# A change to a kernel

A Trainium2 kernel in raw Bass for eight cores. Each change is traced through the code before it is run; then its result is given, and at the end why.

## The inputs

From the reference program:

~~~python
D_MODEL = 2048
BATCH = 8
SEQ = 2048
DEPTH = 1
GRID_W = 64
Q_BLOCK = 128
A_HEADS = 8
A_HEAD_DIM = 64
A_V_DIM = 2 * A_HEAD_DIM
A_WIDTH = A_HEADS * A_V_DIM
B_HEADS = 8
B_KV_HEADS = 2
B_GROUP = B_HEADS // B_KV_HEADS
B_HEAD_DIM = 128
B_WIDTH = B_HEADS * B_HEAD_DIM
ROPE_SECTION = B_HEAD_DIM // 2
ROPE_THETA = 10000.0
N_BRANCHES = 2
IN_SIZES = (
    A_HEADS * 2 * A_HEAD_DIM,
    A_HEADS * 2 * A_HEAD_DIM,
    A_WIDTH,
    A_WIDTH,
    B_HEADS * B_HEAD_DIM,
    B_KV_HEADS * B_HEAD_DIM,
    B_KV_HEADS * B_HEAD_DIM,
    B_WIDTH,
    N_BRANCHES * D_MODEL,
)
IN_COLS = sum(IN_SIZES)
NORM_EPS = 1e-6
def setup_inputs(seed: int = 0) -> dict:
    key = jax.random.key(seed)
    ks = jax.random.split(key, 16)
    f32 = jnp.float32
    def gain(k, n):
        return (jnp.ones((DEPTH, n), f32) + 0.01 * jax.random.normal(k, (DEPTH, n), f32))
    return {
        "x": jax.random.normal(ks[0], (BATCH, SEQ, D_MODEL), f32),
        "norm_g": gain(ks[1], D_MODEL),
        "w_in": jax.random.normal(ks[2], (DEPTH, D_MODEL, IN_COLS), f32) * D_MODEL ** -0.5,
        "a_lambda_q1": 0.1 * jax.random.normal(ks[3], (DEPTH, A_HEAD_DIM), f32),
        "a_lambda_k1": 0.1 * jax.random.normal(ks[4], (DEPTH, A_HEAD_DIM), f32),
        "a_lambda_q2": 0.1 * jax.random.normal(ks[5], (DEPTH, A_HEAD_DIM), f32),
        "a_lambda_k2": 0.1 * jax.random.normal(ks[6], (DEPTH, A_HEAD_DIM), f32),
        "a_subln_g": gain(ks[7], A_V_DIM),
        "b_qnorm_g": gain(ks[8], B_HEAD_DIM),
        "b_knorm_g": gain(ks[9], B_HEAD_DIM),
        "w_proj_a": jax.random.normal(ks[10], (DEPTH, A_WIDTH, D_MODEL), f32) * A_WIDTH ** -0.5,
        "w_proj_b": jax.random.normal(ks[11], (DEPTH, B_WIDTH, D_MODEL), f32) * B_WIDTH ** -0.5,
        "w_out": jax.random.normal(ks[12], (DEPTH, D_MODEL, D_MODEL), f32) * D_MODEL ** -0.5,
        "final_g": jnp.ones((D_MODEL,), f32) + 0.01 * jax.random.normal(ks[13], (D_MODEL,), f32),
    }
~~~

## The kernel

This version passes the check below. Parts that the changes do not touch are left out, as marked.

~~~python
import math
from contextlib import ExitStack
import numpy as np
import concourse.bass as bass
import concourse.mybir as mybir
from concourse.bass_utils import run_bass_kernel_spmd
F32 = mybir.dt.float32
BF16 = mybir.dt.bfloat16
U8 = mybir.dt.uint8
AF = mybir.ActivationFunctionType
ALU = mybir.AluOpType
AX = mybir.AxisListType
S = 2048
D = 2048
KC = 16
NB = 16
BS = 512
# ... lines 18 to 20 left out
GRID_W = 64
NROW = BS // GRID_W
LAM_INIT = 0.8 - 0.6 * math.exp(0.0)
# ... lines 24 to 35 stand in the diff
    def __init__(self, sems, known):
        self.sems = sems
        self.total = {}
        self.value = {}
        self.known = known
    def up(self, name, key, by=1):
        self.total[name] = self.total.get(name, 0) + by
        self.value[(name, key)] = self.total[name]
        return self.sems[name], by
    def of(self, name, key):
        return self.sems[name], (self.known[(name, key)] if self.known else 1)
class Eng:
    def __init__(self, eng):
        self.eng = eng
        self.seen = {}
    def wait_ge(self, sem, value):
        if self.seen.get(id(sem), 0) < value:
            self.seen[id(sem)] = value
            self.eng.wait_ge(sem, value)
def fill_order():
    out = []
    for h in range(8):
        k, q = ("k", "q") if h < 7 else ("kB", "qB")
# ... lines 59 to 67 stand in the diff
        row = [("qB", h, 2), ("pv", J - 2), ("gB", h, 0), ("pv", J - 1), ("qB", h, 3), ("pv", J), ("gB", h, 1),
               ("pv", J + 1), ("qB", h + 1, 0), ("pv", J + 2), ("gB", h, 2), ("pv", J + 3), ("qB", h + 1, 1),
               ("pv", J + 4), ("gB", h, 3), ("pv", J + 5)]
        if h == 0:
            row[3], row[4] = row[4], row[3]
        if h in (1, 2):
            row.insert(3, ("kB", 1, 2 * h - 2))
            row.insert(8, ("kB", 1, 2 * h - 1))
        out.append([x for x in row if x[0] != "qB" or x[1] < 8])
    return [[x for x in row if x] for row in out]
T_EXP, T_MM = 1.22, 0.2157
T_ACT = {"g": 1.86, "gB": 1.86, "kB": 0.6, "qB": 0.6, "n": 0.8, "r": 1.25}
# ... lines 80 to 85 stand in the diff
    order = fill_order()
    for hh, head in enumerate(order):
        branch, h = ("A", hh) if hh < 8 else ("B", hh - 8)
        units = 64 if branch == "A" else 32
# ... lines 90 to 96 stand in the diff
        for u in range(units):
            i = len(rows)
# ... lines 99 to 105 stand in the diff
                                       hh < 7 and (u == units - 1 or pe + T_MM / 2 < total_pe * act / total_act)):
                x, k = steps[at]
                pe += width(x) * T_MM
# ... lines 109 to 111 left out
                else:
                    mine.append((x, k, k + 1))
# ... lines 114 to 119 left out
            assert at == len(steps) or u < units - 1
            parts.append(mine)
    return rows, parts, done, aux
ROWS, PARTS, DONE, AUX = rows_of_program()
NR = len(ROWS)
DONE_ROW = {x: i for i, names in enumerate(DONE) for x in names}
def tile_of(i):
    br, h, u = ROWS[i]
    if br == "A":
        return h * 16 + u // 4, u // 2 % 2, u % 2
    return 128 + h * 16 + u // 2, 0, u % 2
def last_row(T):
    return T * 4 + 3 if T < 128 else 512 + (T - 128) * 2 + 1
def stage0_order():
    out = []
    for nb in range(NB):
        out += [("v0", nb), ("vb", nb)]
        if nb >= 4:
            out.append(("v1", nb - 4))
        if nb in (7, 9, 11, 15):
            out.append(("k", 0, (7, 9, 11, 15).index(nb)))
        if nb in (8, 10, 12):
            out.append(("q", 0, (8, 10, 12).index(nb)))
    return out + [("v1", nb) for nb in range(12, 16)]
def place_banks():
    bank, before = {}, {}
    last = {4: None, 5: None, 6: None}
    free = {4: 0.0, 5: 0.0, 6: 0.0}
# ... lines 148 to 165 stand in the diff
    sq = rs = e = None
    kp, n = {0: None, 1: None}, 0
    for i in range(NR):
        for x in DONE[i]:
            if x[0] == "pv" and x[1] < 64:
                SQ_BEFORE[("n", x[1])], sq = sq, ("n", x[1])
            elif x[0] in ("kB", "qB"):
                SQ_BEFORE[("r", x)], sq = sq, ("r", x)
                s, n = (n % 2, n + 1) if i >= 544 else (0, 0)
                KP_SLOT[x], KP_BEFORE[x], kp[s] = s, kp[s], x
                assert KP_BEFORE[x] is None or i - DONE_ROW[KP_BEFORE[x]] >= AUX_LAG + 2
            elif x[0] in ("g", "gB"):
                E_BEFORE[x], e = e, x
        for a in AUX[i]:
            if a[0] == "n" or a[1][0] == "kB":
# ... lines 181 to 188 left out
    for half in range(2):
# ... lines 190 to 192 left out
WORDER = weight_order()
WSLOT = {k: i % NW for i, k in enumerate(WORDER)}
N_RING = len([k for k in WORDER if k[0] not in ("ga", "gb", "yz")])
def program(nc, known):
    def din(name, shape):
        return nc.dram_tensor(name, list(shape), F32, kind="ExternalInput").ap()
# ... lines 199 to 208 left out
    cid_d = din("cident", [128, 512])
# ... lines 210 to 216 left out
    up, of = C.up, C.of
    def sb(name, cols, dt=BF16):
        return nc.alloc_sbuf_tensor(name, [128, cols], dt).ap()
    U = [sb("u0", KC * 1024), sb("u1", KC * 1024)]
    U3 = [u.rearrange("p (k s) -> p k s", k=KC) for u in U]
    VR = sb("vr", 9 * 2048)
# ... lines 223 to 233 left out
    CID = sb("cid", 512)
    PCOL = sb("pcol_s", 3, F32)
    ROPE = sb("rope", 256, F32)
    SMALL = sb("small", 64, F32)
    SSQ = sb("ssq", 64, F32)
    ident, ones, swapm, dcorr = (CID[:, i * 128:(i + 1) * 128] for i in range(4))
# ... lines 240 to 244 left out
    SUMS, RCP = SMALL[:, 8:10], SMALL[:, 10:12]
    def asum(T, m, half):
        c = 16 + 4 * (T % 4) + 2 * m + half
        return SMALL[:, c:c + 1]
    def rq(h, t, n=1):
        c = 32 + 16 * (h % 2) + t
        return SMALL[:, c:c + n]
    KX = [[KXR[:, (2 * b + m) * 2048:(2 * b + m + 1) * 2048] for m in range(2)] for b in range(2)]
    QX = [QXR[:, m * 2048:(m + 1) * 2048] for m in range(2)]
    P1 = [P1S[:, i * 2048:(i + 1) * 2048] for i in range(3)]
    P2 = [P2R[:, i * 2048:(i + 1) * 2048] for i in range(2)]
    SG = [P1S[:, 6144 + i * BS:6144 + (i + 1) * BS] for i in range(4)]
    WT = [WTR[:, i * 4096:(i + 1) * 4096].rearrange("p (k q) -> p k q", k=NB) for i in range(3)]
    EM = TMP[:, 0:2048].bitcast(F32)
    RA = TMP[:, 2048:4096].bitcast(F32)
    SQ = TMP[:, 4096:5120].bitcast(BF16)
    RS = TMP[:, 5120:7168].bitcast(F32)
# ... lines 262 to 264 left out
    kT = [KX[0][0], VR[:, 8 * 2048:9 * 2048]]
    WKB1 = P2[0].rearrange("p (k c) -> p k c", k=KC)
    oag = [VR[:, h * 2048:(h + 1) * 2048] for h in range(8)]
    obg = [KX[0][1], KX[1][0], KX[1][1], QX[1], KX[0][0], VB[:, 0:2048], P2[0], P2[1]]
# ... lines 269 to 274 stand in the diff
    WV = [[w.rearrange("p (k c) -> p k c", k=8) for w in ws] for ws in WV]
    WVB = TMP[:, 0:8192].bitcast(BF16).rearrange("p (k c) -> p k c", k=KC)
    mT0 = [WTR[:, c * 1024:(c + 1) * 1024] for c in range(12)] + [P1S[:, c * 1024:(c + 1) * 1024] for c in range(4)]
    sa = [TMP[:, i * 4096:i * 4096 + 2048].bitcast(F32) for i in range(2)]
    sbt = [TMP[:, i * 4096 + 2048:i * 4096 + 4096].bitcast(F32) for i in range(2)]
    WO = [[P1[2], P1S[:, 6144:8192], QX[0], VB[:, 2048:4096]],
          [VR[:, i * 2048:(i + 1) * 2048] for i in range(4)],
          [VR[:, i * 2048:(i + 1) * 2048] for i in range(4, 8)],
# ... lines 283 to 287 left out
    JK = VR[:, 8 * 2048:8 * 2048 + BS]
    PSA = nc.alloc_psum_tensor("psA", [128, 2048], F32).ap()
    PSB = nc.alloc_psum_tensor("psB", [128, 2048], F32).ap()
# ... lines 291 to 296 stand in the diff
        t0 = ts * 128 % 1024
        return (mT0[kc] if ts < 8 else U3[0][:, kc, :])[:, t0:t0 + 128]
    OUT = [(ts, ob) for ob in range(4) for ts in range(LEAD)] + [(ts, ob) for ts in range(LEAD, NB) for ob in range(4)]
    def tensor_program(eng):
        pe = Eng(eng)
        def wait_bank(x):
            b = BEFORE[x]
            if b is None:
                return
            if b[0] in ("v0", "vb"):
                pe.wait_ge(*of("ve", b))
            elif b[0] == "v1":
                pe.wait_ge(*of("vd", b))
            elif b[0] in ("k", "q"):
                pe.wait_ge(*of("kv", b))
            elif b[0] in ("g", "gB"):
                pe.wait_ge(*of("sg", b))
            elif b[0] in ("kB", "qB"):
# ... lines 315 to 320 stand in the diff
                pe.wait_ge(*of("sw", b[1]))
        def project(x, lo, hi):
            key = (x[0], x[1])
            if lo == 0:
                wait_bank(x)
                if key == ("kB", 1):
                    pe.wait_ge(*of("dwx", 0))
                else:
                    pe.wait_ge(*of("dw%d" % WSLOT[key], key))
            w = WKB1 if key == ("kB", 1) else W4[:, WSLOT[key]]
            for kc in range(lo, hi):
                r = eng.matmul(PS[BANK[x]][:, :], lhsT=w[:, kc, :], rhs=u_tokens(kc, x[2] * BS, BS),
# ... lines 333 to 350 stand in the diff
                v = VR4[:, J // 8 + 1, kb, :] if J < 64 else VB4[:, (J - 64) // 32, kb, :]
# ... lines 352 to 358 stand in the diff
            elif x[0] == "vb":
                pe.wait_ge(*of("dvb", 0))
                values(x, lambda kc: WVB[:, kc, :], 256)
            elif x[0] == "v1":
# ... lines 363 to 370 stand in the diff
        pe.wait_ge(*of("dcid", 0))
        def scores_a(i):
            T, m, half = tile_of(i)
            h, t = T // 16, T % 16
            if i >= 2:
                pe.wait_ge(*of("ex", i - 2))
            if h:
                pe.wait_ge(*of("dk1", (1, 32)))
            pe.wait_ge(*of("kv", ("k", h, 3)))
            pe.wait_ge(*of("kv", ("q", h, t // 4)))
# ... lines 381 to 396 left out
        def scores_b(i):
            T, m, half = tile_of(i)
            h, t = (T - 128) // 16, T % 16
            gk = h // 4
            pe.wait_ge(*of("ex", i - 2))
            pe.wait_ge(*of("ro", ("kB", gk, 3)))
            pe.wait_ge(*of("ro", ("qB", h, t // 4)))
# ... lines 404 to 407 left out
        def sums(kind, x):
            wait_bank((kind, x))
            if kind == "n":
                pe.wait_ge(*of("qd", x))
                eng.matmul(PS[BANK[("n", x)]][:, 0:256], lhsT=ones, rhs=SQ[:, 0:256], start=True, stop=True).then_inc(*up("nr", ("n", x)))
            else:
                pe.wait_ge(*of("sq", x))
                if x[0] == "qB":
                    for j in range(4):
                        eng.matmul(PS[BANK[("r", x)]][:, j:j + 1], lhsT=SQ[:, j * 128:(j + 1) * 128], rhs=ones[:, 0:1],
                                   start=True, stop=True)
                else:
                    eng.matmul(PS[BANK[("r", x)]][:, :], lhsT=ones, rhs=SQ, start=True, stop=True)
# ... lines 421 to 426 stand in the diff
            else:
                scores_b(i)
            for x, lo, hi in PARTS[i]:
                if x[0] == "pv":
                    weights_by_values(x[1], lo, hi)
                else:
# ... lines 433 to 438 stand in the diff
            key = (x, half, c)
            if n >= 2:
                pe.wait_ge(*of("gt", (n - 2, x)))
            pe.wait_ge(*of("dw%d" % WSLOT[key], key))
            for kc in range(KC):
                r = eng.matmul(PS[j][:, :], lhsT=W4[:, WSLOT[key], kc, :], rhs=u_tokens(kc, half * 1024 + tb * BS, BS),
                               start=(kc == 0), stop=(kc == KC - 1))
            r.then_inc(*up("pj", (x, n)))
        def branch(n, x):
            half, c, tb = n // 32, n // 2 % 16, n % 2
            j = (0 if n % 2 else 4) + (2 if x == "y" else 3)
            key = ("yz", half, c)
            src, k0 = (oag, 0) if x == "y" else (obg, 8)
            t0 = half * 1024 + tb * BS
            if n >= 2:
                pe.wait_ge(*of("mm", (n - 2, x)))
            if x == "y":
                pe.wait_ge(*of("ep", 63))
            else:
                pe.wait_ge(*of("oc", 127))
            pe.wait_ge(*of("dw%d" % WSLOT[key], key))
            for kc in range(8):
                r = eng.matmul(PS[j][:, :], lhsT=W4[:, WSLOT[key], k0 + kc, :], rhs=src[kc][:, t0:t0 + BS],
                               start=(kc == 0), stop=(kc == 7))
            r.then_inc(*up("pj", (x, n)))
        for j in (4, 5, 6):
            b = BANK_LAST[j]
            if b[0] in ("g", "gB"):
                pe.wait_ge(*of("sg", b))
            elif b[0] in ("n", "r"):
# ... lines 469 to 480 stand in the diff
        for n in range(64):
            if n >= 2:
# ... lines 483 to 486 left out
        for g, (ts, ob) in enumerate(OUT):
            if g < 8:
                pe.wait_ge(*of("mg", 62 + g // 4))
                pe.wait_ge(*of("gt", (62 + g // 4, "gb")))
            else:
                pe.wait_ge(*of("ad", g - 8))
            pe.wait_ge(*of("dwo%d" % ob, 3 if ob == 0 else 0))
            if ts >= 8:
                pe.wait_ge(*of("mg", 63))
# ... lines 496 to 499 left out
    def scalar_program(eng):
        act = Eng(eng)
        act.wait_ge(*of("sm", "prod"))
        eng.activation(out=ev, in_=prod, func=AF.Exp).then_inc(*up("nm", "ev"))
        def norm_x(nb):
            ss, ln, rr = (SSQ[:, k * NB + nb:k * NB + nb + 1] for k in range(3))
# ... lines 506 to 519 stand in the diff
            eng.activation(out=VR4[:, 1:5, nb, :], in_=PS[BANK[("v0", nb)]].rearrange("p (s d) -> p s d", s=4),
                           func=AF.Copy).then_inc(*up("ve", ("v0", nb)))
            act.wait_ge(*of("pj", ("vb", nb)))
            eng.activation(out=VB4[:, :, nb, :], in_=PS[BANK[("vb", nb)]][:, 0:256].rearrange("p (s d) -> p s d", s=2),
                           func=AF.Copy).then_inc(*up("ve", ("vb", nb)))
        def exp_row(i):
            T, m, half = tile_of(i)
            act.wait_ge(*of("sc", i))
            if T >= 128:
                dst, scale = P1[T % 3], rq((T - 128) // 16, T % 16)
                act.wait_ge(*of("rs", ("r", ("qB", (T - 128) // 16, T % 16 // 4))))
# ... lines 531 to 540 stand in the diff
                           accum_out=asum(T, m, half)).then_inc(*up("ex", i))
        def silu_exp(x):
            act.wait_ge(*of("pj", x))
            if E_BEFORE[x] is not None:
                act.wait_ge(*of("sg", E_BEFORE[x]))
            eng.activation(out=EM, in_=PS[BANK[x]][:, :], func=AF.Exp, scale=-1.0).then_inc(*up("em", (x, 0)))
# ... lines 547 to 549 left out
            eng.activation(out=EM, in_=EM, func=AF.Exp, scale=-1.0).then_inc(*up("em", x))
        def square(x):
            act.wait_ge(*of("pj", x))
            act.wait_ge(*of("kp", x))
            if SQ_BEFORE[("r", x)] is not None:
                act.wait_ge(*of("nr", SQ_BEFORE[("r", x)]))
            eng.activation(out=SQ, in_=PS[BANK[x]][:, :], func=AF.Square).then_inc(*up("sq", x))
        def rsqrt_queries(x):
            r4 = rq(x[1], 4 * x[2], 4)
            act.wait_ge(*of("nr", ("r", x)))
            eng.activation(out=r4, in_=PS[BANK[("r", x)]][:, 0:4], func=AF.Ln, bias=128 * EPS).then_inc(*up("ln", ("r", x)))
            act.wait_ge(*of("ln", ("r", x)))
            eng.activation(out=r4, in_=r4, func=AF.Exp, scale=-0.5).then_inc(*up("rs", ("r", x)))
# ... lines 563 to 599 left out
        for g, (ts, ob) in enumerate(OUT):
# ... lines 601 to 607 left out
            eng.activation(out=JK, in_=t[:, ob * BS:(ob + 1) * BS], func=AF.Square, accum_out=ss4[:, ob:ob + 1]).then_inc(*up("fn", g))
            if ob == 3:
                ss, ln, rr = (SSQ[:, 32 + 3 * (ts % 8) + k:33 + 3 * (ts % 8) + k] for k in range(3))
                if ts >= 8:
                    act.wait_ge(*of("rd", ts - 8))
                act.wait_ge(*of("fn", g))
                eng.activation(out=JK[:, 0:4], in_=ss4, func=AF.Copy, accum_out=ss).then_inc(*up("fn", ("ss", ts)))
                act.wait_ge(*of("fn", ("ss", ts)))
                eng.activation(out=ln, in_=ss, func=AF.Ln, scale=1.0 / D, bias=EPS).then_inc(*up("fn", ("ln", ts)))
                act.wait_ge(*of("fn", ("ln", ts)))
                eng.activation(out=rr, in_=ln, func=AF.Exp, scale=-0.5).then_inc(*up("fn", ("rr", ts)))
    def vector_program(eng):
# ... lines 620 to 622 left out
        eng.tensor_tensor(out=LPROD, in0=LAMV[:, 0:128], in1=LAMV[:, 128:256], op=ALU.mult).then_inc(*up("sm", "lprod"))
        dve.wait_ge(*of("sm", "lprod"))
        eng.reduce_sum(out=prod, in_=LPROD.rearrange("p (a b) -> p a b", a=2), axis=AX.X).then_inc(*up("sm", "prod"))
        dve.wait_ge(*of("nm", "ev"))
        eng.tensor_tensor(out=lam, in0=SMALL[:, 2:3], in1=SMALL[:, 3:4], op=ALU.subtract).then_inc(*up("sm", "lam"))
        dve.wait_ge(*of("sm", "lam"))
        eng.tensor_scalar(out=neglam, in0=lam, scalar1=LAM_INIT, scalar2=-1.0, op0=ALU.add, op1=ALU.mult).then_inc(*up("sm", "neglam"))
        eng.tensor_scalar(out=sub08, in0=sub_col, scalar1=1.0 - LAM_INIT, scalar2=None, op0=ALU.mult).then_inc(*up("sm", "sub08"))
        def scale_x(nb):
            dve.wait_ge(*of("dng", 0))
# ... lines 633 to 639 stand in the diff
            dve.wait_ge(*of("pj", ("v1", nb)))
            eng.tensor_copy(out=VR4[:, 5:9, nb, :],
                            in_=PS[BANK[("v1", nb)]].rearrange("p (s d) -> p s d", s=4)).then_inc(*up("vd", ("v1", nb)))
        def keys_out(x):
            _, h, tb = x
# ... lines 645 to 649 left out
            r.then_inc(*up("kv", x))
        def queries_out(x):
            _, h, tb = x
            dve.wait_ge(*of("pj", x))
            if h:
                dve.wait_ge(*of("sc", last_row((h - 1) * 16 + 4 * tb + 3)))
            for m in range(2):
# ... lines 657 to 665 stand in the diff
                values_out(nb - 4)
            if nb in (7, 9, 11, 15):
                keys_out(("k", 0, (7, 9, 11, 15).index(nb)))
            if nb in (8, 10, 12):
                queries_out(("q", 0, (8, 10, 12).index(nb)))
        for nb in range(12, 16):
            values_out(nb)
        dve.wait_ge(*of("sm", "sub08"))
        def normalise_a(T):
# ... lines 675 to 677 left out
            dve.wait_ge(*of("ex", i))
            eng.tensor_tensor(out=SUMS, in0=s4[:, :, 0], in1=s4[:, :, 1], op=ALU.add).then_inc(*up("ns", (T, 0)))
            dve.wait_ge(*of("ns", (T, 0)))
            eng.reciprocal(out=RCP, in_=SUMS).then_inc(*up("ns", (T, 1)))
            dve.wait_ge(*of("ns", (T, 1)))
            eng.tensor_scalar(out=P2[T % 2], in0=P2[T % 2], scalar1=RCP[:, 1:2], scalar2=neglam, op0=ALU.mult,
                              op1=ALU.mult).then_inc(*up("ns", (T, 2)))
            eng.tensor_scalar(out=P1[T % 3], in0=P1[T % 3], scalar1=RCP[:, 0:1], scalar2=None, op0=ALU.mult).then_inc(*up("ns", (T, 3)))
            dve.wait_ge(*of("ns", (T, 3)))
            eng.tensor_tensor(out=P1[T % 3], in0=P1[T % 3], in1=P2[T % 2], op=ALU.add).then_inc(*up("wn", T))
        def normalise_b(T):
            i = last_row(T)
            a0 = 16 + 4 * (T % 4)
            dve.wait_ge(*of("ex", i))
            eng.tensor_tensor(out=SUMS[:, 0:1], in0=SMALL[:, a0:a0 + 1], in1=SMALL[:, a0 + 1:a0 + 2], op=ALU.add).then_inc(*up("ns", (T, 0)))
            dve.wait_ge(*of("ns", (T, 0)))
            eng.reciprocal(out=RCP[:, 0:1], in_=SUMS[:, 0:1]).then_inc(*up("ns", (T, 1)))
            dve.wait_ge(*of("ns", (T, 1)))
            eng.tensor_scalar(out=P1[T % 3], in0=P1[T % 3], scalar1=RCP[:, 0:1], scalar2=None, op0=ALU.mult).then_inc(*up("wn", T))
        def output_a(J):
            b = SQ_BEFORE[("n", J)]
            dve.wait_ge(*of("pv", J))
            if J:
                dve.wait_ge(*of("ep", J - 1))
            eng.tensor_copy(out=OT, in_=PS[7][:, 0:256]).then_inc(*up("oc", J))
            dve.wait_ge(*of("oc", J))
            if b is not None:
                dve.wait_ge(*of("nr", b))
            eng.tensor_tensor(out=SQ[:, 0:256], in0=OT, in1=OT, op=ALU.mult).then_inc(*up("qd", J))
        def output_a2(J):
            h, j = J // 8, J % 8
            dve.wait_ge(*of("rs", ("n", J)))
            dve.wait_ge(*of("sg", ("g", h, j // 2)))
            dve.wait_ge(*of("oc", J))
            eng.tensor_tensor(out=OT, in0=OT, in1=RS[:, 0:256], op=ALU.mult).then_inc(*up("rp", ("A", J)))
            dve.wait_ge(*of("rp", ("A", J)))
            eng.scalar_tensor_tensor(out=oag[h][:, j * 256:(j + 1) * 256], in0=OT, scalar=sub08,
                                     in1=SG[j // 2][:, j % 2 * 256:j % 2 * 256 + 256], op0=ALU.mult,
                                     op1=ALU.mult).then_inc(*up("ep", J))
        def output_b(J):
            h, j = (J - 64) // 8, J % 8
            dve.wait_ge(*of("pv", J))
# ... lines 720 to 725 stand in the diff
        def gain_times(x):
            dve.wait_ge(*of("pj", x))
            if KP_BEFORE[x] is not None:
                dve.wait_ge(*of("nr", ("r", KP_BEFORE[x])))
            eng.tensor_scalar(out=KP[KP_SLOT[x]], in0=PS[BANK[x]][:, :], scalar1=gains[x[0]], scalar2=None, op0=ALU.mult).then_inc(*up("kp", x))
        def rope(x):
            kind, h, tb = x
            dst = kT[h] if kind == "kB" else qT
# ... lines 734 to 737 left out
            dve.wait_ge(*of("kp", x))
            for half in range(2):
# ... lines 740 to 746 left out
                eng.tensor_tensor(out=ps[p_, :].rearrange("p (a b) -> p a b", b=64),
                                  in0=ps[p_, :].rearrange("p (a b) -> p a b", b=64), in1=st,
                                  op=ALU.mult).then_inc(*up("rp", (x, 1 + 2 * half)))
                eng.tensor_tensor(out=RA[p_, :].rearrange("p (a b) -> p a b", b=64),
                                  in0=KP[KP_SLOT[x]][p_, :].rearrange("p (a b) -> p a b", b=64), in1=ct,
                                  op=ALU.mult).then_inc(*up("rp", (x, 2 + 2 * half)))
            dve.wait_ge(*of("rp", (x, 4)))
            if kind == "qB":
                dve.wait_ge(*of("sc", last_row((112 if h == 0 else 128 + (h - 1) * 16) + 4 * tb + 3)))
                eng.tensor_tensor(out=dst[:, tb * BS:(tb + 1) * BS], in0=RA, in1=ps, op=ALU.add).then_inc(*up("ro", x))
                return
            eng.tensor_tensor(out=RA, in0=RA, in1=ps, op=ALU.add).then_inc(*up("sw", x))
            dve.wait_ge(*of("sw", x))
# ... lines 760 to 762 left out
            eng.tensor_tensor(out=dst[:, tb * BS:(tb + 1) * BS], in0=RA, in1=RS, op=ALU.mult).then_inc(*up("ro", x))
        def first_after(i):
            for x in DONE[i]:
                if x[0] == "k":
                    keys_out(x)
                elif x[0] == "q":
                    queries_out(x)
                elif x[0] in ("kB", "qB"):
                    gain_times(x)
                elif x[0] == "pv" and x[1] < 64:
# ... lines 773 to 778 stand in the diff
                    silu_end(x)
            for kind, x in AUX[i]:
                if kind == "n":
                    output_a2(x)
                else:
                    rope(x)
        for i in range(NR):
            if i >= 2:
                then_after(i - 2)
            if i >= 1:
                first_after(i - 1)
            T = tile_of(i)[0]
            if i == last_row(T):
                if T < 128:
                    normalise_a(T)
                else:
                    normalise_b(T)
        then_after(NR - 2)
# ... lines 797 to 802 stand in the diff
            j = 0 if n % 2 else 4
            dve.wait_ge(*of("gt", (n, "ga")))
            dve.wait_ge(*of("pj", ("y", n)))
            eng.tensor_tensor(out=sa[n % 2], in0=PS[j + 2][:, :], in1=sa[n % 2], op=ALU.mult).then_inc(*up("mm", (n, "y")))
            dve.wait_ge(*of("gt", (n, "gb")))
            dve.wait_ge(*of("pj", ("z", n)))
            eng.tensor_tensor(out=sbt[n % 2], in0=PS[j + 3][:, :], in1=sbt[n % 2], op=ALU.mult).then_inc(*up("mm", (n, "z")))
            dve.wait_ge(*of("mm", (n, "z")))
            dst = (mT0[c] if half == 0 else U3[0][:, c, :])[:, tb * BS:(tb + 1) * BS]
            eng.tensor_tensor(out=dst, in0=sa[n % 2], in1=sbt[n % 2], op=ALU.add).then_inc(*up("mg", n))
        def finish_tile(ts):
# ... lines 814 to 817 left out
            for half in range(2):
                c_ = slice(half * 1024, half * 1024 + 1024)
                r = eng.scalar_tensor_tensor(out=t[:, c_], in0=t[:, c_], scalar=rr, in1=FG[:, c_], op0=ALU.mult, op1=ALU.mult)
                r.then_inc(*up("rd", (ts, 0) if half == 0 else ts))
        for g, (ts, ob) in enumerate(OUT):
# ... lines 823 to 825 left out
            eng.tensor_tensor(out=t[:, ob * BS:(ob + 1) * BS], in0=PS[(g + 4) % 8][:, :], in1=t[:, ob * BS:(ob + 1) * BS],
                              op=ALU.add).then_inc(*up("ad", g))
# ... lines 828 to 830 left out
    def gpsimd_program(eng):
        pool = Eng(eng)
        def ring(i):
            key = WORDER[i]
            slot = i % NW
            if i in (2, 3):
                pool.wait_ge(*of("pj", ("v0", NB - 1)))
# ... lines 838 to 845 left out
            elif key[0] in ("ga", "gb"):
                src = win_d[CHUNK[key[0]] + key[2]]
            else:
                src = win_d[CHUNK[key[0]] + key[1]]
            eng.dma_start(out=WR[:, slot * 2048:(slot + 1) * 2048], in_=src).then_inc(*up("dw%d" % slot, key, 16))
        def values_weights(hf, q):
            src = wv_d[hf][:, q * 2048:(q + 1) * 2048].rearrange("p (k c) -> p k c", k=4)
            eng.dma_start(out=WV[hf][q // 2][:, q % 2 * 4:q % 2 * 4 + 4, :], in_=src).then_inc(*up("dv%d" % hf, q, 16))
# ... lines 854 to 859 stand in the diff
        for q in range(4):
            pool.wait_ge(*of("xb", q))
            values_weights(1, q)
        pool.wait_ge(*of("xb", 4))
# ... lines 864 to 870 stand in the diff
        pool.wait_ge(*of("mz", ("k", 1)))
        for m in range(2):
            positions(QX[m], qaug_d, "daug", ("q", m))
# ... lines 874 to 876 left out
        pool.wait_ge(*of("pj", ("v1", NB - 1)))
        for m in range(2):
            eng.memset(KX[1][m][64:128, :], 0.0).then_inc(*up("mz", ("k1", m)))
        pool.wait_ge(*of("mz", ("k1", 1)))
        for m in range(2):
            positions(KX[1][m], kaug_d, "dk1", m)
        for i in range(4, len(WORDER)):
            ring(i)
            if WORDER[i] == ("gB", 0):
                pool.wait_ge(*of("wn", 127))
                eng.dma_start(out=P2[0], in_=win_d[CHUNK["kB"] + 1]).then_inc(*up("dwx", 0, 16))
# ... lines 888 to 892 left out
        eng.dma_start(out=VR[:, 0:8192], in_=wout_d[1]).then_inc(*up("dwo1", 0, 16))
        eng.dma_start(out=VR[:, 8192:16384], in_=wout_d[2]).then_inc(*up("dwo2", 0, 16))
        eng.dma_start(out=KXR, in_=wout_d[3]).then_inc(*up("dwo3", 0, 16))
    def sync_program(eng):
        sp = Eng(eng)
        eng.dma_start(out=PCOL[:, :], in_=pcol_d[:, :]).then_inc(*up("dc0", 0, 16))
        eng.dma_start(out=LAMV, in_=lamv_d[:, :]).then_inc(*up("dc1", 0, 16))
        eng.dma_start(out=xs[0], in_=x_d[0:128, :]).then_inc(*up("dx0", 0, 16))
        eng.dma_start(out=NG, in_=ng_d[:, :]).then_inc(*up("dng", 0, 16))
# ... lines 902 to 920 stand in the diff
        for ts in range(4):
            x_tile(ts)
        sp.wait_ge(*of("pj", ("z", 63)))
        for ts in range(4, NX):
            x_tile(ts)
        sp.wait_ge(*of("mg", 63))
        eng.dma_start(out=FG, in_=fg_d[:, :]).then_inc(*up("dfg", 0, 16))
        for ts in range(NB):
            rows_ = slice(ts * 128, (ts + 1) * 128)
            if ts == NB - 1:
                sp.wait_ge(*of("rd", (ts, 0)))
                eng.dma_start(out=out_d[rows_, 0:1024], in_=xh[ts % NX][:, 0:1024]).then_inc(*up("do%d" % (ts % NX), (ts, 0), 16))
                sp.wait_ge(*of("rd", ts))
                eng.dma_start(out=out_d[rows_, 1024:2048], in_=xh[ts % NX][:, 1024:2048]).then_inc(*up("dlast", 0, 16))
                continue
            sp.wait_ge(*of("rd", ts))
            eng.dma_start(out=out_d[rows_, :], in_=xh[ts % NX]).then_inc(*up("do%d" % (ts % NX), ts, 16))
            if ts + NX < NB:
                sp.wait_ge(*of("do%d" % (ts % NX), ts))
                x_tile(ts + NX)
        for ts in range(NB - NX, NB - 1):
            sp.wait_ge(*of("do%d" % (ts % NX), ts))
        sp.wait_ge(*of("do%d" % ((NB - 1) % NX), (NB - 1, 0)))
        sp.wait_ge(*of("dlast", 0))
# ... lines 945 to 958 left out
def make_consts(S):
    ident = np.eye(128, dtype=np.float32)
# ... lines 961 to 973 left out
    rows = np.arange(32, dtype=np.float32)
# ... lines 975 to 1024 left out
def kernel(x, norm_g, w_in, a_lambda_q1, a_lambda_k1, a_lambda_q2, a_lambda_k2, a_subln_g, b_qnorm_g,
           b_knorm_g, w_proj_a, w_proj_b, w_out, final_g):
    x = np.asarray(x)
    B, S, _ = x.shape
# ... lines 1029 to 1036 left out
~~~

## The check

Each version is built for the chip and then run in the instruction-level simulator with its race detector on. The run must end, and the outputs must be finite and agree with the reference within bounds. A version can fail by a data race, a semaphore race, a deadlock, NaN or inf, wrong values, a read of memory that it has not written, or a refusal by the build. The simulator fills memory that was never written with NaN and refuses most reads of bytes that still belong to an earlier tile.

## Change 1, to the kernel above

~~~diff
--- before.py
+++ after.py
@@ -24,12 +24,13 @@
 NW = 4
 NX = 7
 LEAD = 7
+T_TR = 0.63
 CHUNK = {"q": 0, "k": 8, "g": 16, "qB": 24, "kB": 32, "gB": 34, "ga": 42, "gb": 58}
 SEMS = ("pj", "sc", "pv", "nr", "ot",
         "nm", "ve", "ex", "em", "sq", "ln", "rs", "gt", "fn",
-        "sm", "xb", "vd", "kv", "ns", "wn", "sg", "oc", "qd", "ep", "kp", "rp", "sw", "ro", "mm", "mg", "ad", "rd", "mz",
+        "sm", "xb", "vd", "kv", "ns", "wn", "sg", "oc", "qd", "ep", "kp", "rp", "sw", "ro", "mm", "mg", "ad", "rd", "mz", "xt", "ud", "ua",
         "dc0", "dc1", "dng", "drope", "dcid", "dv0", "dv1", "dvb", "daug", "dk1", "dwx", "dfg", "dlast",
-        "dt0", "dt1", "dt2") \
+        "tr", "tv") \
     + tuple(f"dw{i}" for i in range(NW)) + tuple(f"dx{i}" for i in range(NX)) + tuple(f"do{i}" for i in range(NX)) \
     + tuple(f"dwo{i}" for i in range(4))
 class Counts:
@@ -59,9 +60,11 @@
         n = h + 1 if h < 7 else 0
         prev = [("pv", 8 * (h - 1) + j) if h else None for j in (6, 7)]
         pv = [("pv", 8 * h + j) for j in range(6)]
-        row = [("q", h, 3), prev[0], (k, n, 0), prev[1], ("g", h, 0), (k, n, 1), pv[0], (k, n, 2), pv[1],
-                    ("g", h, 1), pv[2], (k, n, 3), pv[3], (q, n, 0), ("g", h, 2), pv[4], (q, n, 1), pv[5],
-                    (q, n, 2), ("g", h, 3)]
+        late = [(q, n, 0), pv[3]] if h < 7 else [pv[3], (q, n, 0)]
+        last = [(q, n, 2), pv[5]] if h < 7 else [pv[5], (q, n, 2)]
+        row = [("q", h, 3), prev[0], (k, n, 0), ("g", h, 0), prev[1], (k, n, 1), pv[0], (k, n, 2), pv[1],
+                    ("g", h, 1), pv[2], (k, n, 3), *late, ("g", h, 2), pv[4], (q, n, 1),
+                    *last, ("g", h, 3)]
         out.append([x for x in row if x != ("qB", 0, 2)])
     for h in range(8):
         J = 64 + 8 * h
@@ -80,6 +83,12 @@
 AUX_LAG = 3
 def width(x):
     return 0.5 if x[0] == "pv" else 1.0
+def turn_row(T, c):
+    return 4 * T + 7 + c if T < 128 else 512 + 2 * (T - 128) + 4 + c
+TURN = [[] for _ in range(768 + 12)]
+for T_ in range(256):
+    for c_ in range(2):
+        TURN[turn_row(T_, c_)].append((T_, c_))
 def rows_of_program():
     rows, parts = [], []
     done, aux = [[] for _ in range(768 + 12)], [[] for _ in range(768 + 12)]
@@ -90,7 +99,7 @@
         steps = [(x, k) for x in head for k in range(16)]
         total_act = units * T_EXP + sum(T_ACT.get(x[0], T_ACT["n"] if x[0] == "pv" and x[1] < 64 else 0.0)
                                         + (T_ACT["r"] if x[0] in ("kB", "qB") else 0.0) for x in head)
-        total_pe = units * 2 * T_MM + sum(width(x) * T_MM for x, k in steps)
+        total_pe = units * 2 * T_MM + T_TR * sum(len(TURN[len(rows) + u]) for u in range(units)) + sum(width(x) * T_MM for x, k in steps)
         quarters = [(n, k) for n, x in enumerate(head) for k in ((8, 16) if x[0] == "pv" else (4, 8, 12, 16))]
         act = pe = 0.0
         at = 0
@@ -99,7 +108,7 @@
             rows.append((branch, h, u))
             act += T_EXP + sum(T_ACT.get(x[0], 0.0) for x in (done[i - 1] if i else []))
             act += sum(T_ACT[a[0]] for a in (aux[i - 1] if i else []))
-            pe += 2 * T_MM
+            pe += 2 * T_MM + T_TR * len(TURN[i])
             mine = []
             goal = (u + 1) * len(quarters) // units
             while at < len(steps) and (at < 16 * quarters[goal - 1][0] + quarters[goal - 1][1] if goal and hh >= 7 else
@@ -148,18 +157,25 @@
     for n, x in enumerate(stage0_order()):
         b = 4 + n % 3
         bank[x], before[x], last[b] = b, last[b], x
-    def take(x, until):
-        b = min(free, key=lambda j: (free[j], j))
+    def take(x, until, row):
+        closed = [j for j in free if not (last[j] in DONE_ROW and DONE_ROW[last[j]] > row)]
+        b = min(closed, key=lambda j: (free[j], j))
         bank[x], before[x], last[b], free[b] = b, last[b], x, until
     for i in range(NR):
         for x, lo, hi in PARTS[i]:
             if x[0] != "pv" and lo == 0:
-                take(x, DONE_ROW[x] + (3.0 if x[0][0] == "g" else 2.0))
+                take(x, DONE_ROW[x] + (3.0 if x[0][0] == "g" else 2.0), i)
         for kind, x in AUX[i]:
-            take((kind, x), i + (1.3 if kind == "r" and x[0] == "qB" else 1.7))
+            take((kind, x), i + (1.3 if kind == "r" and x[0] == "qB" else 1.7), i)
             if kind == "r":
-                take(("w", x), i + 3.2)
+                take(("w", x), i + 3.2, i)
+        for T, c in TURN[i]:
+            take(("t", T, c), i + 1.2, i)
     return bank, before, last
+for i_ in range(NR):
+    for x_, lo_, hi_ in PARTS[i_]:
+        if x_[0] == "pv" and lo_ == 0:
+            assert turn_row(2 * x_[1] + 1, 1) < i_
 BANK, BEFORE, BANK_LAST = place_banks()
 SQ_BEFORE, RS_BEFORE, E_BEFORE, KP_BEFORE, KP_SLOT = {}, {}, {}, {}, {}
 def chain_uses():
@@ -269,6 +285,7 @@
     xs = [WTR[:, i * 4096:(i + 1) * 4096].bitcast(F32) for i in range(2)]
     xb = P1[0:2]
     NG = P2R.bitcast(F32)
+    JX = VR[:, 0:2048]
     LAMV = ROPE
     LPROD = TMP[:, 8192:8704].bitcast(F32)
     WV = [[WR[:, 4096:8192], P1S[:, 4096:8192]], [KXR[:, 4096:8192], WTR[:, 8192:12288]]]
@@ -291,6 +308,8 @@
     PS = [(PSA if j < 4 else PSB)[:, (j % 4) * 512:(j % 4 + 1) * 512] for j in range(8)]
     def pair(i):
         return PSA[:, (i % 2) * 1024:(i % 2 + 1) * 1024]
+    def turn_bank(T, c):
+        return PS[2 * (T - 254) + c if T >= 254 else BANK[("t", T, c)]][:, :].bitcast(BF16)
     def u_tokens(kc, t0, n):
         return U3[t0 // 1024][:, kc, t0 % 1024:t0 % 1024 + n]
     def m_of(ts, kc):
@@ -315,6 +334,8 @@
                 pe.wait_ge(*of("sq", b))
             elif b[0] in ("n", "r"):
                 pe.wait_ge(*of("ln", b))
+            elif b[0] == "t":
+                pe.wait_ge(*of("tv", b))
             elif b[1][0] == "qB":
                 pe.wait_ge(*of("ro", b[1]))
             else:
@@ -333,18 +354,32 @@
                                start=(kc == 0), stop=(kc == KC - 1))
             if hi == KC:
                 r.then_inc(*up("pj", x))
+        def wait_tile(nb):
+            pe.wait_ge(*of("ud", nb))
+            pe.wait_ge(*of("ua", nb))
+        def transposes(nb):
+            pe.wait_ge(*of("dcid", 0))
+            pe.wait_ge(*of("xb", nb))
+            if nb >= 2:
+                pe.wait_ge(*of("ud", nb - 2))
+                pe.wait_ge(*of("ua", nb - 2))
+            for kc in range(KC):
+                bank = PS[2 * (nb % 2) + kc // 8][:, :].bitcast(BF16)
+                r = eng.transpose(bank[:, kc % 8 * 128:(kc % 8 + 1) * 128], xb[nb % 2][:, kc * 128:(kc + 1) * 128], ident)
+                if kc % 8 == 7:
+                    r.then_inc(*up("xt", (nb, kc // 8)))
         def values(x, w, n):
             wait_bank(x)
             nb = x[1]
-            pe.wait_ge(*of("dt%d" % (nb % 2), ("x", nb)))
+            wait_tile(nb)
             for kc in range(KC):
                 r = eng.matmul(PS[BANK[x]][:, 0:n], lhsT=u_tokens(kc, nb * 128, 128), rhs=w(kc),
                                start=(kc == 0), stop=(kc == KC - 1))
             r.then_inc(*up("pj", x))
         def weights_by_values(J, lo, hi):
             if lo == 0:
-                pe.wait_ge(*of("dt%d" % (2 * J % 3), 2 * J))
-                pe.wait_ge(*of("dt%d" % ((2 * J + 1) % 3), 2 * J + 1))
+                pe.wait_ge(*of("tv", ("t", 2 * J, 1)))
+                pe.wait_ge(*of("tv", ("t", 2 * J + 1, 1)))
                 if J:
                     pe.wait_ge(*of("oc", J - 1))
             for kb in range(lo, hi):
@@ -352,7 +387,10 @@
                 r = eng.matmul(PS[7][:, 0:256], lhsT=v, rhs=WT[J % 3][:, kb, :], start=(kb == 0), stop=(kb == NB - 1))
             if hi == NB:
                 r.then_inc(*up("pv", J))
+        transposes(0)
         for x in stage0_order():
+            if x[0] == "v0" and x[1] + 1 < NB:
+                transposes(x[1] + 1)
             if x[0] == "v0":
                 pe.wait_ge(*of("dv0", 3))
                 values(x, lambda kc: WV[0][kc // 8][:, kc % 8, :], 512)
@@ -363,8 +401,8 @@
                 pe.wait_ge(*of("dv1", 3))
                 values(x, lambda kc: WV[1][kc // 8][:, kc % 8, :], 512)
             else:
-                pe.wait_ge(*of("dt0", ("x", 4 * x[2] + 2)))
-                pe.wait_ge(*of("dt1", ("x", 4 * x[2] + 3)))
+                wait_tile(4 * x[2] + 2)
+                wait_tile(4 * x[2] + 3)
                 project(x, 0, KC)
         pe.wait_ge(*of("nm", (NB - 1, 0)))
         pe.wait_ge(*of("daug", (("k", 1), 32)))
@@ -421,6 +459,15 @@
                 wait_bank(("w", x))
                 pe.wait_ge(*of("kp", x))
                 eng.matmul(PS[BANK[("w", x)]][:, :], lhsT=swapm, rhs=KP[KP_SLOT[x]], start=True, stop=True).then_inc(*up("nr", ("r", x)))
+        def turn(T, c):
+            x = ("t", T, c)
+            if T < 254:
+                wait_bank(x)
+            pe.wait_ge(*of("wn", T))
+            for k in range(8):
+                kb = 8 * c + k
+                r = eng.transpose(turn_bank(T, c)[:, k * 128:(k + 1) * 128], P1[T % 3][:, kb * 128:(kb + 1) * 128], ident)
+            r.then_inc(*up("tr", x))
         for i in range(NR):
             if i < 512:
                 scores_a(i)
@@ -433,6 +480,8 @@
                     project(x, lo, hi)
             for kind, x in AUX[i]:
                 sums(kind, x)
+            for T, c in TURN[i]:
+                turn(T, c)
         def gate(n, x):
             half, c, tb = n // 32, n // 2 % 16, n % 2
             j = (0 if n % 2 else 4) + (x == "gb")
@@ -469,12 +518,20 @@
                 pe.wait_ge(*of("ln", b))
             elif b[0] == "w":
                 pe.wait_ge(*of("ro", b[1]))
+            elif b[0] == "t":
+                pe.wait_ge(*of("tv", b))
             else:
                 pe.wait_ge(*of("sq", b))
         gate(0, "ga")
         weights_by_values(126, 0, NB)
+        pe.wait_ge(*of("ex", NR - 2))
+        turn(254, 0)
+        turn(254, 1)
         gate(0, "gb")
         pe.wait_ge(*of("ex", NR - 1))
+        turn(255, 0)
+        turn(255, 1)
+        pe.wait_ge(*of("tv", ("t", 254, 1)))
         gate(1, "ga")
         weights_by_values(127, 0, NB)
         gate(1, "gb")
@@ -506,14 +563,21 @@
             act.wait_ge(*of("dx%d" % (nb % 2), nb))
             if nb:
                 act.wait_ge(*of("nm", (nb - 1, 0)))
-            eng.activation(out=PSA, in_=xs[nb % 2], func=AF.Square, accum_out=ss).then_inc(*up("nm", (nb, 0)))
+            eng.activation(out=JX, in_=xs[nb % 2], func=AF.Square, accum_out=ss).then_inc(*up("nm", (nb, 0)))
             act.wait_ge(*of("nm", (nb, 0)))
             eng.activation(out=ln, in_=ss, func=AF.Ln, scale=1.0 / D, bias=EPS).then_inc(*up("nm", (nb, 1)))
             act.wait_ge(*of("nm", (nb, 1)))
             eng.activation(out=rr, in_=ln, func=AF.Exp, scale=-0.5).then_inc(*up("nm", (nb, 2)))
+        def half_out(nb):
+            act.wait_ge(*of("xt", (nb, 1)))
+            eng.activation(out=U3[nb // 8][:, 8:16, nb % 8 * 128:(nb % 8 + 1) * 128], in_=PS[2 * (nb % 2) + 1][:, :].bitcast(BF16).rearrange(
+                "p (k s) -> p k s", k=8), func=AF.Copy).then_inc(*up("ua", nb))
         norm_x(0)
+        half_out(0)
         norm_x(1)
         for nb in range(NB):
+            if nb + 1 < NB:
+                half_out(nb + 1)
             if nb + 2 < NB:
                 norm_x(nb + 2)
             act.wait_ge(*of("pj", ("v0", nb)))
@@ -531,10 +595,9 @@
             else:
                 dst, scale = (P2[T % 2] if m else P1[T % 3]), float(2.0 ** (-(T // 16 + 1)))
             if m == 0 and half == 0 and T >= 3:
-                act.wait_ge(*of("dt%d" % (T % 3), T - 3))
+                act.wait_ge(*of("tr", ("t", T - 3, 1)))
             if m == 0 and half == 0 and T < 3:
-                act.wait_ge(*of("dt0", ("x", 14)))
-                act.wait_ge(*of("dt1", ("x", 15)))
+                act.wait_ge(*of("xt", (NB - 1, 1)))
             if m == 1 and half == 0 and T >= 2:
                 act.wait_ge(*of("wn", T - 2))
             eng.activation(out=dst[:, half * 1024:(half + 1) * 1024], in_=pair(i), func=AF.Exp, scale=scale,
@@ -633,7 +696,7 @@
             dve.wait_ge(*of("dx%d" % (nb % 2), nb))
             dve.wait_ge(*of("nm", (nb, 2)))
             if nb >= 2:
-                dve.wait_ge(*of("dt%d" % (nb % 2), ("x", nb - 2)))
+                dve.wait_ge(*of("xt", (nb - 2, 1)))
             eng.scalar_tensor_tensor(out=xb[nb % 2], in0=xs[nb % 2], scalar=SSQ[:, 2 * NB + nb:2 * NB + nb + 1], in1=NG,
                                      op0=ALU.mult, op1=ALU.mult).then_inc(*up("xb", nb))
         def values_out(nb):
@@ -657,9 +720,16 @@
                 r = eng.tensor_scalar(out=QX[m][0:64, tb * BS:(tb + 1) * BS], in0=PS[BANK[x]][64 * m:64 * m + 64, :],
                                       scalar1=float(2.0 ** (h - 2)), scalar2=None, op0=ALU.mult)
             r.then_inc(*up("kv", x))
+        def half_out(nb):
+            dve.wait_ge(*of("xt", (nb, 0)))
+            eng.tensor_copy(out=U3[nb // 8][:, 0:8, nb % 8 * 128:(nb % 8 + 1) * 128], in_=PS[2 * (nb % 2)][:, :].bitcast(BF16).rearrange(
+                "p (k s) -> p k s", k=8)).then_inc(*up("ud", nb))
         scale_x(0)
+        half_out(0)
         scale_x(1)
         for nb in range(NB):
+            if nb + 1 < NB:
+                half_out(nb + 1)
             if nb + 2 < NB:
                 scale_x(nb + 2)
             if nb >= 4:
@@ -720,6 +790,13 @@
             dve.wait_ge(*of("sg", ("gB", h, j // 2)))
             eng.tensor_tensor(out=obg[h][:, j * 256:(j + 1) * 256], in0=PS[7][:, 0:256],
                               in1=SG[j // 2][:, j % 2 * 256:j % 2 * 256 + 256], op=ALU.mult).then_inc(*up("oc", J))
+        def turn_out(T, c):
+            J = T // 2
+            if J >= 3:
+                dve.wait_ge(*of("pv", J - 3))
+            dve.wait_ge(*of("tr", ("t", T, c)))
+            eng.tensor_copy(out=WT[J % 3][:, 8 * c:8 * c + 8, T % 2 * 128:T % 2 * 128 + 128],
+                            in_=turn_bank(T, c).rearrange("p (k q) -> p k q", k=8)).then_inc(*up("tv", ("t", T, c)))
         def silu_end(x):
             dve.wait_ge(*of("em", x))
             eng.tensor_tensor(out=SG[x[2]], in0=PS[BANK[x]][:, :], in1=EM, op=ALU.mult).then_inc(*up("sg", x))
@@ -773,6 +850,8 @@
                     output_a(x[1])
                 elif x[0] == "pv":
                     output_b(x[1])
+            for T, c in TURN[i]:
+                turn_out(T, c)
         def then_after(i):
             for x in DONE[i]:
                 if x[0] in ("g", "gB"):
@@ -797,6 +876,9 @@
         first_after(NR - 1)
         then_after(NR - 1)
         output_b(126)
+        for T in (254, 255):
+            turn_out(T, 0)
+            turn_out(T, 1)
         output_b(127)
         for n in range(64):
             half, c, tb = n // 32, n // 2 % 16, n % 2
@@ -854,6 +936,7 @@
         def positions(dst, src, sem, key):
             for r0 in (0, 32):
                 eng.dma_start(out=dst[64 + r0:68 + r0, :], in_=src[r0:r0 + 4, :]).then_inc(*up(sem, (key, r0), 16))
+        eng.dma_start(out=CID, in_=cid_d[:, :]).then_inc(*up("dcid", 0, 16))
         for q in range(4):
             values_weights(0, q)
         eng.dma_start(out=TMP[:, 0:8192].bitcast(BF16), in_=wvb_d[:, :]).then_inc(*up("dvb", 0, 16))
@@ -864,7 +947,6 @@
         ring(0)
         pool.wait_ge(*of("xb", 5))
         ring(1)
-        eng.dma_start(out=CID, in_=cid_d[:, :]).then_inc(*up("dcid", 0, 16))
         for m in range(2):
             eng.memset(QX[m][64:128, :], 0.0).then_inc(*up("mz", ("q", m)))
             eng.memset(KX[0][m][64:128, :], 0.0).then_inc(*up("mz", ("k", m)))
@@ -902,19 +984,10 @@
         eng.dma_start(out=xs[1], in_=x_d[128:256, :]).then_inc(*up("dx1", 1, 16))
         for nb in range(NB):
             sp.wait_ge(*of("xb", nb))
-            eng.dma_start_transpose(out=U3[nb // 8][:, :, nb % 8 * 128:(nb % 8 + 1) * 128],
-                                    in_=xb[nb % 2]).then_inc(*up("dt%d" % (nb % 2), ("x", nb), 16))
             if nb + 2 < NB:
                 eng.dma_start(out=xs[nb % 2], in_=x_d[(nb + 2) * 128:(nb + 3) * 128, :]).then_inc(*up("dx%d" % (nb % 2), nb + 2, 16))
         sp.wait_ge(*of("sm", "prod"))
         eng.dma_start(out=ROPE, in_=crope_d[:, :]).then_inc(*up("drope", 0, 16))
-        for T in range(256):
-            J = T // 2
-            if J >= 3:
-                sp.wait_ge(*of("pv", J - 3))
-            sp.wait_ge(*of("wn", T))
-            eng.dma_start_transpose(out=WT[J % 3][:, :, T % 2 * 128:T % 2 * 128 + 128],
-                                    in_=P1[T % 3]).then_inc(*up("dt%d" % (T % 3), T, 16))
         def x_tile(ts):
             eng.dma_start(out=xh[ts % NX], in_=x_d[ts * 128:(ts + 1) * 128, :]).then_inc(*up("dx%d" % (ts % NX), ("E", ts), 16))
         sp.wait_ge(*of("pj", ("gb", 63)))
~~~

### Trace

1. The diff, in order.
- Names: `T_TR`; semaphores `xt`, `ud`, `ua`, `tr`, `tv` replace `dt0..dt2`.
- `fill_order` reorders branch A rows.
- `turn_row`/`TURN`: two turns per tile T, 512 in all; `total_pe` and `pe` include them.
- `take` gets `row`; turns take banks 4 to 6; an assert guards `pv`.
- `JX = VR[:, 0:2048]`; `turn_bank` is a bf16 view of one bank.
- PE: `wait_bank` case `t`, `wait_tile`, `transposes`, `turn`, new tail.
- ACT: square junk goes to `JX`; `half_out`; `exp_row` waits move to `tr`/`xt`.
- DVE: `scale_x` wait moves, plus `half_out` and `turn_out`.
- Pool: the `CID` load moves first. SP: both DMA transpose groups go.

2. Operand legality. `transposes` puts 8 blocks of 128 bf16 in a bank: 1024 × 2 = 2048 bytes, exactly one. Inputs are bf16 and so are the outputs. The Trainium skill's PSUM page says that a transpose writes its input dtype, that aligned unit-step pairs land at their own addresses, and that VectorE and ScalarE may read any dtype from PSUM. Copies go to SBUF. All are legal.

3. `CID` before first use. Does `ident` arrive in time? `transposes` waits on `dcid`, incremented once by 16, by the moved load. `CID` has its own `sb` allocation. Closed.

4. Stage 0, first trips. nb=0: DVE `scale_x(0)` gives `xb` 0; PE writes banks 0 and 1, `xt` 1 and 2. DVE reads bank 0 after `(0,0)`, while PE may write bank 1; ACT reads bank 1 after `(0,1)`. nb=1 uses banks 2 and 3. nb=2 returns to 0 and 1 behind `ud` 0 and `ua` 0. No bank has two engines in it.

5. Is there a cycle in stage 0? PE does `transposes(nb+1)` before `v0 nb`. That needs `xb` nb+1, which DVE issues in its trip nb-1, after `half_out(nb)`. At nb=8: DVE trip 7 has `half_out(8)`, `scale_x(9)`, `values_out(3)`, `keys_out`; `half_out(8)` needs `transposes(8)`, issued before `v0 7`. ACT trip 8 does `half_out(9)` before waiting for `pj` of `v0 8`, matching PE order. Nothing loops back.

6. Buffers of stage 0. `xb[nb%2]` is rewritten after `xt (nb-2,1)`; the skill's TensorE page says matmuls complete in program order, so the first half is read too. `U3` readers call `wait_tile`; `k` at tb=3 runs at nb=15 behind tile 15, and `ud`, `ua` each count on one engine. `JX` is slot 0 of `VR`, while values go to slots 1 to 8; `oag[0]` uses it only for branch A outputs, after stage 0. Each square waits on the former one's `nm`. The `PSA` junk writes that would have hit banks 0 to 3 are gone.

7. Scores after stage 0. `scores_a(0)` writes banks 0 and 1, last read for tile 14, and bank pair 2 and 3 for tile 15. PE passed `wait_tile(15)` in `v0 15`. Closed.

8. Main loop slots. T=0: last row 3, `wn` 0 by DVE trip 3, turns at rows 7 and 8. `exp_row` of T=3 (row 12) waits `tr ("t",0,1)`: PE row 8. Middle T=200: first row 656, last 657; turns at 660, 661; T=203 starts at row 662 and waits for row 661. PE at 661 waits `wn` 200, which needs `ex` 657. T=253 has turns 766 and 767; T=254 starts at 768, outside `NR`, so the tail handles it. The boundary T=127 (515, 516) and T=128 (516, 517) share a row in list order.

9. `WT` reuse on DVE. `turn_out` waits `pv J-3`, then `tr`. Could DVE block while PE needs it? Branch A: J=3 turns at row 31; `pv 0` comes about 5 of 16 work units into 64 rows, near row 20 to 22. Branch B, J=67: turn row 512+12+4=528; `pv 64` is around row 523 to 525. Head 7 has 40 quarters in 32 rows: `pv 120` ends in trip 14 of the head, against a limit of 16, so before it. PE's own read waits `tv` of both tiles, and the assert requires that the second turn row lie strictly earlier; the reordered rows put `pv 3` and `pv 5` later, where the bound (37 and 53) needs them.

10. Bank choice for turns. A key in `DONE_ROW` still running is excluded. In branch B, a `qB` finished at row r has sums at r+3, when `gB` is usually open. `r` takes one bank (until i+1.3), `w` another (i+3.2), so the turn of that row takes the bank of `r` and PE waits `ln`. `ln` needs `nr`, incremented by the `w` matmul already issued. Does ACT reach `rsqrt_queries` before it needs row i+1's scores? ACT's main loop is left out. The printed release figure 1.3 is consistent with an early `ln`, but settles nothing. No cycle follows from the printed lines.

11. Other bank waits. A turn on the bank of an earlier turn waits `tv`, done in DVE's `first_after(i-1)`, trip i, which needs at most `ex` i-1. A turn on the `w` bank of a `qB` two rows later waits `ro`, emitted in trip i+1. A finished `gB` has release +3.0, beyond the `silu_end` of trip +2. These close.

12. The tail. PE: `BANK_LAST` may be `t`, now handled. `turn(254)` uses banks 0 and 1 after `ex` 766, row 766 being even; `turn(255)` uses 2 and 3 after `ex` 767. `gate(1,"ga")` writes bank 0 after `tv ("t",254,1)`. `weights_by_values(127)` waits `tv` 255 before y and z of n=1 use banks 2 and 3. DVE order `output_b(126)`, turns out, `output_b(127)` matches PE: `pv 126` precedes the turns.

13. Removed waits. Old `dt` waits had counterparts at every printed place: `values`, `k`/`q`, `exp_row`, `scale_x`, `weights_by_values`. SP's `xs` reload keeps `xb`, whose producer has waited for the square of that tile. First `WT` writes over `xs` follow `wn` 0, long after both reads. P1 overwritten by `mT0` comes after `tr` 255.

14. Weighing. Every new write, read and bank has a printed wait. The riskiest access is a turn into the bank of `r` in its own row, closed for data by `pe.wait_ge(*of("ln", b))`; only its liveness rests on left-out ACT lines. The forecast is a pass, with a deadlock as the main alternative.

Verdict before the run: it passes the check (chance of passing: 71 in 100).

### Result

The version deadlocked.

~~~text
DeadlockException: Deadlock detected!
simulate(): machine quiescent with 5 timeline(s) still parked — deadlock:
  Core 0: PE waits for DVE, DVE waits for PE.
  Core 0: PE is stuck at I-7997 (EventSemaphore, just before kernel.py:461): s_tv (Sem150) is 232 and must be >= 233. DVE I-25179 (TensorCopy, kernel.py:798) would add 1, but comes 3 instructions after I-25176, where DVE is stuck; 279 more instructions would add to it.
  Core 0: DVE is stuck at I-25176 (EventSemaphore, just before kernel.py:776): s_nr (Sem103) is 57 and must be >= 58. PE I-7999 (Matmult, kernel.py:461) would add 1, but comes 2 instructions after I-7997, where PE is stuck; 46 more instructions would add to it.
  Core 0: SP is stuck at I-28401 (EventSemaphore, just before kernel.py:992): s_pj (Sem100) is 143 and must be >= 470. PE I-8034 (Matmult, kernel.py:353) would add 1, but comes 37 instructions after I-7997, where PE is stuck; 328 more instructions would add to it.
  Core 0: PL is stuck at I-28132 (EventSemaphore, just before kernel.py:969): s_wn (Sem119) is 118 and must be >= 128. DVE I-25200 (TensorTensor, kernel.py:757) would add 1, but comes 24 instructions after I-25176, where DVE is stuck; 137 more instructions would add to it.
  Core 0: ACT is stuck at I-20711 (EventSemaphore, just before kernel.py:603): s_sc (Sem101) is 473 and must be >= 474. PE I-8011 (Matmult, kernel.py:423) would add 1, but comes 14 instructions after I-7997, where PE is stuck; 294 more instructions would add to it.
~~~

## Trying a fix

PE, in row 472, waits in `wait_bank(("w", x))` for `s_tv` 233, turn (116, 0) of row 471. DVE would emit it in `first_after(471)`, but sits before line 776 in `output_a(56)`, wanting `s_nr` 58, which that same w matmul of `("kB", 0, 1)` gives. The new `take(("t", T, c), ...)` made the cycle. ACT waits for `s_sc` 474 before serving row 472's sums, so a turn waiting there for `ln` of its own row likely hangs too. Rows 507 to 508 and 515 to 517 repeat the pattern. The repair tried here aims at turns ahead of same-row sums, w apart from its r, and no DVE wait for future sums. Moving only `turn_out` forward misses row 516's turns, behind `output_a(62)`.

~~~diff
--- before.py
+++ after.py
@@ -158,7 +158,9 @@
         b = 4 + n % 3
         bank[x], before[x], last[b] = b, last[b], x
+    busy = dict.fromkeys(free, -1)
     def take(x, until, row):
         closed = [j for j in free if not (last[j] in DONE_ROW and DONE_ROW[last[j]] > row)]
-        b = min(closed, key=lambda j: (free[j], j))
+        b = min(closed, key=lambda j: (busy[j] >= row, free[j], j))
+        busy[b] = DONE_ROW.get(x, row - 1 if x[0] == "t" else row)
         bank[x], before[x], last[b], free[b] = b, last[b], x, until
     for i in range(NR):
@@ -166,10 +168,10 @@
             if x[0] != "pv" and lo == 0:
                 take(x, DONE_ROW[x] + (3.0 if x[0][0] == "g" else 2.0), i)
+        for T, c in TURN[i]:
+            take(("t", T, c), i + 1.2, i)
         for kind, x in AUX[i]:
             take((kind, x), i + (1.3 if kind == "r" and x[0] == "qB" else 1.7), i)
             if kind == "r":
                 take(("w", x), i + 3.2, i)
-        for T, c in TURN[i]:
-            take(("t", T, c), i + 1.2, i)
     return bank, before, last
 for i_ in range(NR):
@@ -479,8 +481,8 @@
                 else:
                     project(x, lo, hi)
+            for T, c in TURN[i]:
+                turn(T, c)
             for kind, x in AUX[i]:
                 sums(kind, x)
-            for T, c in TURN[i]:
-                turn(T, c)
         def gate(n, x):
             half, c, tb = n // 32, n // 2 % 16, n % 2
@@ -766,9 +768,10 @@
             eng.tensor_scalar(out=P1[T % 3], in0=P1[T % 3], scalar1=RCP[:, 0:1], scalar2=None, op0=ALU.mult).then_inc(*up("wn", T))
         def output_a(J):
-            b = SQ_BEFORE[("n", J)]
             dve.wait_ge(*of("pv", J))
             if J:
                 dve.wait_ge(*of("ep", J - 1))
             eng.tensor_copy(out=OT, in_=PS[7][:, 0:256]).then_inc(*up("oc", J))
+        def square_a(J):
+            b = SQ_BEFORE[("n", J)]
             dve.wait_ge(*of("oc", J))
             if b is not None:
@@ -853,4 +856,7 @@
             for T, c in TURN[i]:
                 turn_out(T, c)
+            for x in (DONE[i - 2] if i >= 2 else []):
+                if x[0] == "pv" and x[1] < 64:
+                    square_a(x[1])
         def then_after(i):
             for x in DONE[i]:
~~~

The square of `output_a(J)` moves two rows later, behind the turns of that row, so DVE no longer waits for sums ahead of it. Turns precede sums on PE, and `take` prefers a bank whose last user closed in an earlier row, which keeps w off the bank of its own r. The sums of J still find `qd` three rows after `pv`. The risk lies in left-out ACT order, a row short of banks, or a race in the untested tail. Chance of passing: 66 in 100.

The patched version passed the check.

The pass confirms that the cycle is gone and hid no second deadlock; no chip run was made. The patch cures the fault and keeps all the turns. It gives up running a row's sums before its turns, and squares `OT` two rows later. No run tested a hunk alone, so the `busy` order and turns before sums are not proven necessary. `busy` only prefers a bank, so "keeps w off the bank of its own r" is no guarantee. The ACT order was guessed at left-out lines.

## Why change 1 failed

The rule comes from the code: in two in-order queues, no wait may stand ahead of the work that the other queue needs before it can meet that wait. Before the change the same `output_a` wait was harmless. The turns were DMA transposes issued by SP, took no PSUM bank and had no copy in the DVE's queue.

A chip would be harmed too: the waits are unsatisfiable semaphore waits, which the Trainium skill's page on hangs lists as a cause.

The trace in hindsight. Step 11 went wrong: "A turn on the bank of an earlier turn waits `tv`, done in DVE's `first_after(i-1)`, trip i, which needs at most `ex` i-1." Of the uses that can follow a turn on its bank, only another turn was tested, not `r` or `w` sums. What precedes `turn_out` inside `first_after` was assumed harmless, though `AUX_LAG = 3` lets a `pv` finish before the row whose sums give the `nr` that `output_a` awaits. The patched version takes that wait out of `output_a`.

Other slips: step 11 places `ro` in trip i+1, while `then_after(i - 2)` gives two trips after the sums. Step 10 raised liveness, but only about ACT and `ln`. Step 14 then left liveness open for that one access alone, though PE's wait for `tv` depends on what stands ahead of `turn_out` in the DVE's queue.

To carry over. When PSUM copies are added to an engine's queue, list every later user of each bank they hold, and check that no wait queued ahead of the copy depends on one of those users or on work queued behind it.
